# A change to a kernel

A Trainium2 kernel in raw Bass. Each change is traced through the code before it is run; then its result is given, and at the end why.

## The inputs

From the reference program:

~~~python
D_MODEL = 2048
BATCH = 1
SEQ = 256
DEPTH = 2
DEC_BATCH = 8
DEC_SEQ = 8
PAST_LEN = 2048
PAGE_SIZE = 128
N_MIXERS = 2
N_CONV_LAYERS = (DEPTH + 1) // 2
N_MLSTM_LAYERS = DEPTH // 2
CONV_WIDTH = 31
CONV_STATE = CONV_WIDTH - 1
N_HEADS = 8
DV_HEAD = D_MODEL // N_HEADS
DQK_HEAD = DV_HEAD // 2
CHUNK = 64
D_FF = -(-8 * D_MODEL // (3 * 256)) * 256
RMS_EPS = 1e-6
LN_EPS = 1e-5
kernel_name = 'hybrid_conformer_conv_mlstm_decoder_step'
_drawn_inputs = setup_inputs
def setup_inputs(seed: int = 0) -> dict:
    key = jax.random.key(seed)
    ks = iter(jax.random.split(key, 40))
    def nrm(shape, scale):
        return scale * jax.random.normal(next(ks), shape, jnp.float32)
    D = D_MODEL
    NC, NM = N_CONV_LAYERS, N_MLSTM_LAYERS
    HK = N_HEADS * DQK_HEAD
    HV = N_HEADS * DV_HEAD
    return {
        'x_prompt': nrm((BATCH, SEQ, D), 1.0),
        'x_sample': nrm((DEC_BATCH, DEC_SEQ, D), 1.0),
        'cache_conv': nrm((NC, DEC_BATCH, CONV_STATE, D), 0.5),
        'state_C': nrm((NM, DEC_BATCH, N_HEADS, DQK_HEAD, DV_HEAD), 0.3),
        'state_n': nrm((NM, DEC_BATCH, N_HEADS, DQK_HEAD), 0.3),
        'state_m': nrm((NM, DEC_BATCH, N_HEADS), 0.5),
        'conv_w_pw1': nrm((NC, D, 2 * D), D ** -0.5),
        'conv_b_pw1': nrm((NC, 2 * D), 0.02),
        'conv_w_dw': nrm((NC, CONV_WIDTH, D), CONV_WIDTH ** -0.5),
        'conv_b_dw': nrm((NC, D), 0.02),
        'conv_ln_g': 1.0 + nrm((NC, D), 0.05),
        'conv_ln_b': nrm((NC, D), 0.02),
        'conv_w_pw2': nrm((NC, D, D), D ** -0.5),
        'conv_b_pw2': nrm((NC, D), 0.02),
        'mlstm_w_q': nrm((NM, D, HK), D ** -0.5),
        'mlstm_w_k': nrm((NM, D, HK), D ** -0.5),
        'mlstm_w_v': nrm((NM, D, HV), D ** -0.5),
        'mlstm_w_o': nrm((NM, D, HV), D ** -0.5),
        'mlstm_w_i': nrm((NM, D, N_HEADS), D ** -0.5),
        'mlstm_b_i': -3.0 + nrm((NM, N_HEADS), 0.1),
        'mlstm_w_f': nrm((NM, D, N_HEADS), D ** -0.5),
        'mlstm_b_f': 3.0 + nrm((NM, N_HEADS), 0.1),
        'mlstm_g_norm': 1.0 + nrm((NM, HV), 0.05),
        'mlstm_w_out': nrm((NM, HV, D), HV ** -0.5),
        'ffn_w_gate': nrm((DEPTH, D, D_FF), D ** -0.5),
        'ffn_w_up': nrm((DEPTH, D, D_FF), D ** -0.5),
        'ffn_w_down': nrm((DEPTH, D_FF, D), D_FF ** -0.5),
        'norm_mix_pre': 1.0 + nrm((DEPTH, D), 0.05),
        'norm_mix_post': 1.0 + nrm((DEPTH, D), 0.05),
        'norm_ffn_pre': 1.0 + nrm((DEPTH, D), 0.05),
        'norm_ffn_post': 1.0 + nrm((DEPTH, D), 0.05),
    }
def setup_inputs(seed=0):
    import zlib
    import numpy as np
    out = dict(_drawn_inputs(seed))
    spreads = {}
    factors = {}
    for name, (base, spread) in spreads.items():
        noise = np.random.default_rng([zlib.crc32(name.encode()), seed]).standard_normal(out[name].shape)
        drawn = base * np.exp(spread * noise) if base else spread * noise
        out[name] = __import__('jax').numpy.asarray(drawn.astype(out[name].dtype))
    for name, factor in factors.items():
        out[name] = (out[name] * factor).astype(out[name].dtype)
    return out
~~~

## The kernel

This version passes the check below. Parts that the changes do not touch are left out, as marked.

~~~python
from contextlib import ExitStack
import concourse.bass as bass
from concourse import mybir
ALU = mybir.AluOpType
ACT = mybir.ActivationFunctionType
F32 = mybir.dt.float32
F32R = mybir.dt.float32r
P = 128
BIG = -1.0e30
AHEAD = 3
SLOTS = 4
BANKS = 4
class Phase:
    def __init__(self, name, units, groups, dmas):
        self.name, self.units, self.groups, self.dmas = name, units, groups, dmas
# ... lines 16 to 19 left out
    order = [Phase("pw1", C // 2, C // 2, 2), Phase("pw2", C // 2, C // 4, 2), *ups(0),
             Phase("qkv", C // 2, H, 3), Phase("o", C // 2, C // 4, 3), Phase("out", C // 2, C // 4, 2), *ups(1)]
    unit = group = landed = 0
    for p in order:
        p.unit0, p.group0, p.landed0 = unit, group, landed
# ... lines 25 to 41 left out
):
    _, TP, D = x_prompt.shape
    B, L, _ = x_sample.shape
    TS = B * L
    T = TP + TS
    C = D // P
    _, _, H, DK, DV = state_C.shape
    W = conv_w_dw.shape[1]
    TAIL = W - 1
# ... lines 51 to 56 left out
    UNSPLIT = ph["pw1"].units * ph["pw1"].groups
# ... lines 58 to 60 left out
    up_first = {"up0a": 0, "up0b": segs[0] // 2, "up1a": FC // 2, "up1b": FC // 2 + segs[0] // 2}
    seg_of = {"a": 0, "b": segs[0]}
    sq_no = {"pw2": 0, "down0b": 1, "out": 2, "down1b": 3}
    sq_preps = ["pw1", "up0a", "qkv", "up1a"]
    posts = ["up0a", "qkv", "up1a", "end"]
    POST_K = [3, 5, 7, 9]
# ... lines 67 to 72 stand in the diff
            return ctx.enter_context(nc.semaphore(name))
        at = [(nc.sbuf_base + 63) // 64 * 64]
        def sb(name, shape, dt=F32, place=None):
            size = 4
            for n in shape[1:]:
                size *= n
            where = at[0] if place is None else place[0]
            nxt = (where + size + 31) // 32 * 32
            if place is None:
                at[0] = nxt
            else:
                place[0] = nxt
            return nc.alloc_sbuf_tensor_at(name, list(shape), dt, offset=where)
        x = sb("x", [P, C, T])
        xh = sb("xh", [P, C, T], F32R)
        xl_at = at[0]
        xl = sb("xl", [P, C, T], F32R)
        xg = sb("xg", [P, C, T], place=[at[0] - 2 * C * T * 4])
        assert at[0] % 32 == 0 and (C * T * 4) % 32 == 0
# ... lines 92 to 99 stand in the diff
        shared_end = at[0]
        vrows = sb("vrows", [P, 2, P])
        n_wdw = W * C
        vcol = sb("vcol", [P, 2 * P + n_wdw])
        ident = sb("ident", [P, P])
        ones = sb("ones", [P, P])
        eps = sb("eps", [P, 2])
        rx = sb("rx", [P, T])
        rp = sb("rp", [P, T])
        root = sb("root", [P, T])
        sq = sb("sq", [P, 2, 2, T])
        acc = sb("acc", [P, T])
        accA = sb("accA", [P, T])
        accB = sb("accB", [P, T])
        acc2 = sb("acc2", [P, 2, T], place=[at[0] - 2 * T * 4])
        tA = sb("tA", [P, 2, T])
        tB_at = at[0]
        tB = sb("tB", [P, 2, T])
# ... lines 118 to 120 left out
        m0 = sb("m0", [H, B])
        mask_p = sb("mask_p", [P, TP])
        mask_s = sb("mask_s", [TS, TS])
        seg = sb("seg", [TS, B])
        assert at[0] <= nc.sbuf_usable_end, at[0]
        here = [shared_at]
# ... lines 127 to 140 stand in the diff
        WIN, LANES, WSLOTS = TAIL + L, TP // L + B, 3
        u_win = pair("u_win", WSLOTS, WIN * LANES)
        assert spare[0] <= xl_at + C * T * 4
        assert here[0] <= shared_end
        here = [shared_at]
        cell = lambda name, shape: sb(name, shape, place=here)
# ... lines 147 to 170 left out
        here = [shared_at]
# ... lines 172 to 177 left out
        here = [shared_at]
        y_rows = sb("y_rows", [P, 3, D], place=here)
        PS = ctx.enter_context(nc.psum_tensor("PS", [P, 8, 512], F32))
# ... lines 181 to 195 left out
        def vec(name, c, n=1):
            return vcol[:, bass.ds(c + v_at[name], n)]
        raw_in = [sem(f"raw_in{s}") for s in range(SLOTS)]
        hi_done, lo_done, units_used = sem("hi_done"), sem("lo_done"), sem("units_used")
        bank_done = sem("bank_done")
        banks_read = sem("banks_read")
        x_in = [sem("x_in0"), sem("x_in1")]
        vec_in, wdw_in, cache_in, gates_in, C0_in = (sem(n) for n in ("vec_in", "wdw_in", "cache_in", "gates_in", "C0_in"))
        consts_ready, vec_turned, vec_ready = sem("consts_ready"), sem("vec_turned"), sem("vec_ready")
        x_turned, cache_turned, cache_ready = sem("x_turned"), sem("cache_turned"), sem("cache_ready")
        prep_scaled, prep_front, prep_act = sem("prep_scaled"), sem("prep_front"), sem("prep_act")
        prep_sq, prep_hi, prep_lo, prep_sum = sem("prep_sq"), sem("prep_hi"), sem("prep_lo"), sem("prep_sum")
        pair_sum = sem("pair_sum")
        stat_sum, stat_root, stat_inv, ln_step = sem("stat_sum"), sem("stat_root"), sem("stat_inv"), sem("ln_step")
        sums_clear = sem("sums_clear")
        br_out, br_sq, br_acc = sem("br_out"), sem("br_sq"), sem("br_acc")
# ... lines 212 to 217 stand in the diff
        masks_ready, w_if_ready = sem("masks_ready"), sem("w_if_ready")
        head_rows, tables, scores, kv_turned = sem("head_rows"), sem("tables"), sem("scores"), sem("kv_turned")
        decay_in, decay_exp, qw_ready, qn_ready = sem("decay_in"), sem("decay_exp"), sem("qw_ready"), sem("qn_ready")
        kw_ready, kw_seq_ready, v_ready, prob_ready = sem("kw_ready"), sem("kw_seq_ready"), sem("v_ready"), sem("prob_ready")
        den_done, den_abs, den_max, den_inv, num_done = (sem(n) for n in ("den_done", "den_abs", "den_max", "den_inv", "num_done"))
        inter_done, inter_ready = sem("inter_done"), sem("inter_ready")
        hq_ready, hq_sq, hq_sum, hq_ln, hq_rs, hn_ready = (
            sem(n) for n in ("hq_ready", "hq_sq", "hq_sum", "hq_ln", "hq_rs", "hn_ready"))
        Cp_done, Cp_read, Cs_done, C_new, n_scaled, n_done = (
            sem(n) for n in ("Cp_done", "Cp_read", "Cs_done", "C_new", "n_scaled", "n_done"))
        o_gate = sem("o_gate")
        C_out, Cp_out, m_out, n_turned, n_copied, y_turned, y_copied, y_out, stored = (
            sem(n) for n in ("C_out", "Cp_out", "m_out", "n_turned", "n_copied", "y_turned", "y_copied", "y_out", "stored"))
        def landed(phase, k, s):
            return phase.landed0 + 16 * phase.dmas * (k + 1)
        def bank_of(group):
            return (group % 2) * BANKS
        def wait_bank(eng, p, g, m):
            if m < BANKS - 1:
                eng.wait_ge(bank_done, g * 3 + (3 * p.group0 + m + 1))
            else:
# ... lines 239 to 244 stand in the diff
            return g * 3 + sq_no[p.name] * 3 * (C // BANKS)
        def weight_dmas(p, g, j, slot):
            pair = lambda ap: ap.rearrange("(k p) n -> p k n", p=P)
            rows2 = lambda w, first: pair(w)[:, first:first + 2, :]
            half = BANKS // 2 * P
            if p.name == "pw1":
                w = rows2(conv_w_pw1[0], 2 * j)
# ... lines 252 to 261 left out
            else:
                w, first = {"pw2": (conv_w_pw2[0], 0), "o": (mlstm_w_o[0], 0), "out": (mlstm_w_out[0], 0)}.get(
# ... lines 264 to 273 left out
        def _(sp):
            for k in range(2):
                cols = slice(k * D // 2, (k + 1) * D // 2)
                for t in range(2):
                    sp.dma_start(x_rows[:, t, cols], x_prompt[0, t * P:(t + 1) * P, cols]).then_inc(x_in[k], 16)
                sp.dma_start(x_rows2[:, cols], x_sample.rearrange("b t d -> (b t) d")[:, cols]).then_inc(x_in[k], 16)
                if k == 0:
                    sp.wait_ge(vec_in, 16 * len(vec_dmas))
            def load(p, g, j, k_in_phase, n):
                slot = j % SLOTS if p.units % SLOTS == 0 else k_in_phase % SLOTS
                if p is ph["pw1"] or isinstance(n, int) and n < UNSPLIT + SLOTS:
                    if not isinstance(n, int) or n >= SLOTS:
# ... lines 286 to 292 stand in the diff
                first = 0
                if p.name in ("pw1", "pw2"):
# ... lines 295 to 304 stand in the diff
                for t in range(2):
                    sp.dma_start(y_prompt[0, t * P:(t + 1) * P, cols], y_rows[:, t, cols]).then_inc(y_out, 16)
                sp.dma_start(y_sample.rearrange("b t d -> (b t) d")[:, cols], y_rows[0:TS, 2, cols]).then_inc(y_out, 16)
            sp.wait_ge(y_out, 16 * 3 * (C // 4))
        @block.gpsimd
        def _(pool):
            g = nc.gpsimd
            g.memset(ident[:, :], 0.0).then_inc(consts_ready, 1)
# ... lines 313 to 350 left out
            last = g.affine_select(out=seg[:, :], in_=seg[:, :], compare_op=ALU.is_ge, fill=0.0, base=L - 1,
                                   pattern=[[L, B]], channel_multiplier=-1)
            last.then_inc(masks_ready, 1)
            pool.wait_ge(stat_root, 2)
            g.memset(accA[:, :], 0.0).then_inc(conv_sum, 1)
            g.memset(accB[:, :], 0.0).then_inc(conv_sum, 1)
            def conv_sums(c):
                pool.wait_ge(conv_sq, c + 1)
# ... lines 359 to 370 stand in the diff
            g.memset(keep_row[:, :], 1.0)
            g.memset(cut_row[:, :], 0.0).then_inc(masks_ready, 1)
            pool.wait_ge(masks_ready, 4)
            g.memset(keep_row[:, 0:1], 0.0)
            g.memset(keep_row[:, TP:T:L], 0.0)
            g.memset(cut_row[:, 0:1], BIG)
            g.memset(cut_row[:, TP:T:L], BIG).then_inc(masks_ready, 1)
            pool.wait_ge(row_dve, M_STEPS)
            with nc.allow_non_contiguous_dma(reason="64 stabilisers"):
                pool.dma_start(m_prompt.rearrange("l b h -> h (l b)"), m_row[:, TP - 1:TP]).then_inc(m_out, 16)
# ... lines 381 to 401 left out
        def window(p, w, split, before):
            fixed = isinstance(w, int)
            for j in range(p.units):
                for f in before.get(j, []):
                    f()
                k = j + AHEAD
                if p is ph["pw1"] and not (fixed and w * p.units + k >= UNSPLIT):
                    continue
                if fixed:
                    u = w * p.units + k
                    q, r = p, u
                    if u >= p.units * p.groups:
                        if p.name not in follows:
                            continue
                        q, r = follows[p.name], u - p.units * p.groups
                    split(q, r // SLOTS, (q.unit0 + r) % SLOTS, q.unit0 + r)
                else:
                    split(p, w * (p.units // SLOTS) + k // SLOTS, k % SLOTS, w * p.units + (p.unit0 + k))
            for f in before.get(p.units, []):
                f()
        @block.scalar
        def _(act):
            s = nc.scalar
            def split(p, quad, slot, n):
                act.wait_ge(raw_in[slot], landed(p, quad, slot))
                if not isinstance(n, int) or n >= UNSPLIT + SLOTS:
                    act.wait_ge(units_used, n - (SLOTS - 1))
                s.activation(hi[:, slot, :, :], raw[:, slot, :, :], ACT.Copy).then_inc(hi_done, 1)
            def stat(k, *pieces):
                act.wait_ge(stat_sum, k)
                for src, dst in pieces:
                    last = s.activation(dst, src, ACT.Sqrt, bias=eps[:, 0:1], scale=1.0 / D)
                    last.then_inc(stat_root, 1)
            def squares(p, local, group):
                b = bank_of(group)
                for m in range(BANKS):
                    chunk = local * BANKS + m
                    written = br_out if m < BANKS - 1 else banks_read
                    if p.name in ("pw2", "out"):
                        wait_bank(act, p, local, m)
                        if p.name == "pw2":
                            ins = s.activation(branch[:, chunk, :], PS[:, b + m, 0:T], ACT.Identity, bias=vec("b_pw2", chunk))
                        else:
                            ins = s.activation(branch[:, chunk, :], PS[:, b + m, 0:T], ACT.Copy)
# ... lines 446 to 449 left out
            def plain_out(p, local, group):
                wait_bank(act, p, local, BANKS - 1)
                b = bank_of(group)
                s.activation(branch[:, bass.ds(local * BANKS, BANKS), :], PS[:, bass.ds(b, BANKS), 0:T],
                             ACT.Copy).then_inc(banks_read, 1)
            def up_first_half(e):
                act.wait_ge(up_gate, e + 1)
                s.activation(tA[:, :, :], tA[:, :, :], ACT.Silu).then_inc(up_silu, 1)
            def up_second_half(e, chunk):
                act.wait_ge(up_prod, e + 1)
                s.activation(hh[:, bass.ds(chunk, 2), :], tB[:, :, :], ACT.Copy).then_inc(up_hi, 1)
            def glu(local):
                act.wait_ge(glu_in, local + 1)
# ... lines 463 to 479 stand in the diff
                    act.wait_ge(conv_step, conv_done(c))
                    if c >= 2:
                        act.wait_ge(conv_sum, 2 * c)
                    s.activation(sq[:, 0, i, :], branch[:, c, :], ACT.Square).then_inc(conv_sq, 1)
            def prep_square(name, j):
                if name != "pw1":
# ... lines 486 to 492 left out
            def prep(name, j):
                q = C // 2 * prep_no[name] + j
                if name in ("pw1", "up0a", "qkv", "up1a"):
                    layer_norm = {"pw1": "mix_pre0", "up0a": "ffn_pre0", "qkv": "mix_pre1", "up1a": "ffn_pre1"}[name]
                    act.wait_ge(prep_front, q + 1)
                    for c in (2 * j, 2 * j + 1):
                        last = s.activation((xg if name == "pw1" else xh)[:, c, :], x[:, c, :], ACT.Copy,
                                            scale=vec(layer_norm, c))
# ... lines 501 to 518 left out
            def preps(name, then=()):
                out = {j: [lambda j=j: prep(name, j)] for j in range(C // 2)}
                out[C // 2] = list(then)
                return out
# ... lines 523 to 534 left out
            first = ph["pw1"]
            def cache_turn(j):
                act.wait_ge(cache_turned, j + 1)
                for i in range(2):
                    last = s.activation(u_smp[:, 2 * j + i, :, 0:TAIL], PS[:, 4 + j % 4, i * B * TAIL:(i + 1) * B * TAIL].rearrange(
                        "p (b t) -> p b t", b=B), ACT.Copy)
                last.then_inc(cache_ready, 1)
            before = preps("pw1", [lambda: stat_rx(1, 0)])
            for j in range(C // 2):
# ... lines 544 to 575 stand in the diff
            def ffn(l, k_stat, prev):
                a, da, b, db = (ph[f"{n}{l}{s_}"] for s_ in "ab" for n in ("up", "down"))
                before = preps(f"up{l}a")
                bank = BANKS * ((a.group0 - 1) % 2)
                before[0] = [lambda: squares(prev, prev.groups - 1, a.group0 - 1),
                             lambda: stat(k_stat, (PS[:, bank, 0:T], root[:, :]))] + before[0]
                window(a, 0, split, before)
# ... lines 583 to 670 left out
        def _(dve):
            v = nc.vector
            done = [None]
            def split(p, quad, slot, n):
                dve.wait_ge(hi_done, n + (1 - UNSPLIT))
                v.tensor_tensor(lo[:, slot, :, :], raw[:, slot, :, :], hi[:, slot, :, :].bitcast(F32),
                                ALU.subtract).then_inc(lo_done, 1)
                done[0] = n + (1 - UNSPLIT)
            def fence():
                dve.wait_ge(lo_done, done[0])
            def wide(t, n=2):
                return t[:, :].rearrange("p (a t) -> p a t", a=1).broadcast_to([P, n, T])
# ... lines 683 to 695 left out
            def clear_acc():
                fence()
                v.memset(acc[:, :], 0.0).then_inc(br_acc, 1)
            def inverse(k, dst, src=None):
                dve.wait_ge(stat_root, ROOTS[k])
                v.reciprocal(dst[:, :], root[:, :]).then_inc(stat_inv, 1)
                dve.wait_ge(stat_inv, k)
# ... lines 703 to 723 left out
            def glu_out_part(local):
                for i in range(2):
                    c = local * 2 + i
                    dve.wait_ge(glu_sig, local * 2 + (i + 1))
                    v.scalar_tensor_tensor(out=u_prm[:, c, TAIL:TAIL + TP], in0=tA[:, i, 0:TP], scalar=vec("b_pw1", c),
                                           in1=tB[:, i, 0:TP], op0=ALU.add, op1=ALU.mult)
                    last = v.scalar_tensor_tensor(
# ... lines 731 to 734 left out
            def conv_taps(local, taps):
                if taps[0] == 0:
                    dve.wait_ge(u_laid, 2 * local + 2)
                for j in taps:
                    for i in range(2):
                        c = local * 2 + i
                        out, u = branch[:, c, :], u_win[:, c % WSLOTS, j * LANES:j * LANES + T]
                        w_j = vec("w_dw", c + j * C)
                        if j == 0:
                            v.tensor_scalar(out, u, w_j, vec("b_dw", c), ALU.mult, ALU.add).then_inc(conv_step, 1)
                        else:
                            dve.wait_ge(conv_step, local * (2 * W) + (2 * (j - 1) + i + 2))
# ... lines 747 to 752 stand in the diff
                glu_in_part(local, local)
# ... lines 754 to 759 stand in the diff
                if name == "pw1":
                    for c in (2 * j, 2 * j + 1):
                        dve.wait_ge(x_turned, c + 1)
                        last = v.tensor_copy(x[:, c, :], PS[:, 4 + c % 4, 0:T])
                    last.then_inc(prep_front, 1)
                elif name in ("up0a", "qkv", "up1a", "end"):
                    post = {"up0a": "mix_post0", "qkv": "ffn_post0", "up1a": "mix_post1", "end": "ffn_post1"}[name]
                    k = posts.index(name)
                    for n in ((0, 1) if j == 0 else (j + 1,) if j + 1 < C // 2 else ()):
                        pair = slice(2 * n, 2 * n + 2)
                        v.tensor_tensor(branch[:, pair, :], branch[:, pair, :], wide(rp), ALU.mult).then_inc(prep_scaled, 1)
                    dve.wait_ge(prep_scaled, C // 2 * k + j + 1)
                    for c in (2 * j, 2 * j + 1):
                        last = v.scalar_tensor_tensor(out=x[:, c, :], in0=branch[:, c, :], scalar=vec(post, c),
# ... lines 774 to 780 stand in the diff
                    dve.wait_ge(o_gate, j // 2 + 1)
                    v.tensor_tensor(hn[:, two, :], hn[:, two, :], branch[:, two, :], ALU.mult).then_inc(prep_front, 1)
            def pair_add(name, j):
                k = C // 2 * (sq_preps.index(name) - 1) + j
                dve.wait_ge(prep_sq, k + C // 2 + 1)
                if j == 0:
                    v.tensor_copy(acc2[:, :, :], sq[:, 0, :, :]).then_inc(pair_sum, 1)
# ... lines 788 to 790 left out
            def prep_back_part(name, j):
                k = C // 2 * prep_no[name] + j
                dve.wait_ge(prep_hi, k + 1)
                two = slice(2 * j, 2 * j + 2)
                if name in ("pw2", "out"):
                    src = sq[:, j % 2, :, :] if name == "pw2" else hn[:, two, :]
                    v.tensor_tensor(xl[:, two, :], src, xh[:, two, :].bitcast(F32), ALU.subtract).then_inc(prep_lo, 1)
                else:
                    pre = {"pw1": "mix_pre0", "up0a": "ffn_pre0", "qkv": "mix_pre1", "up1a": "ffn_pre1"}[name]
                    for c in (2 * j, 2 * j + 1):
                        last = v.scalar_tensor_tensor(out=xl[:, c, :], in0=x[:, c, :], scalar=vec(pre, c),
                                                      in1=xh[:, c, :].bitcast(F32), op0=ALU.mult, op1=ALU.subtract)
                    last.then_inc(prep_lo, 1)
            def preps(name, first=(), then=()):
                n = C // 2
                out = {j: [lambda j=j: prep_back_part(name, j)] if name != "pw1" else [] for j in range(n)}
                if name != "pw1":
                    for j in range(n):
                        out[max(0, j - 1)].insert(0 if j == 0 else len(out[j - 1]), lambda j=j: prep_front_part(name, j))
                if name == "qkv":
                    for j in range(n):
                        out.setdefault(j + 1, []).append(lambda j=j: pair_add(name, j))
                out[0] = list(first) + out[0]
                out[n] = out.get(n, []) + list(then)
                return out
# ... lines 816 to 821 left out
            first = ph["pw1"]
# ... lines 823 to 825 left out
            dve.wait_ge(vec_ready, 2)
            def zero_past():
                dve.wait_ge(x_turned, C)
                v.memset(u_prm[:, :, 0:TAIL], 0.0).then_inc(conv_step, 1)
            window(first, 0, split, preps("pw1", then=[zero_past, lambda: inverse(1, rx)]))
            p = first
# ... lines 832 to 856 stand in the diff
                with dve.Fori(start, p.groups - 1) as w:
                    done[0] = w * p.units + (p.unit0 + AHEAD - UNSPLIT)
                    window(p, w, split, make(w))
                w = p.groups - 1
                done[0] = w * p.units + (p.unit0 + AHEAD - UNSPLIT)
                window(p, w, split, make(w))
            looped(p, lambda w: squares_window(p, w))
            def ffn(l, k_inv, prev):
# ... lines 865 to 867 left out
                for up, down in ((a, da), (b, db)):
                    e0 = up_first[up.name]
                    def up_window(w):
                        group, e = w + (up.group0 - 1), w + (e0 - 1)
# ... lines 872 to 1044 left out
        def _(pe):
# ... lines 1046 to 1067 left out
            def group(p, g, before=None, single=False, rep=0):
                before = before or {}
                glob = g + p.group0
                rhs = (hh, hl) if p.name[:4] == "down" else (xh, xl)
                b = 0 if single else bank_of(glob)
                if not isinstance(g, int) or glob >= 2:
                    pe.wait_ge(banks_read, glob if single else glob - 1)
                for j in range(p.units):
                    for f in before.get(j, []):
                        f()
                    u = rep * p.units + j
                    n = g * p.units + (p.unit0 + j)
                    unit(p, b, j, u % SLOTS, g * (p.units // SLOTS) + j // SLOTS, n, *rhs)
                for f in before.get(p.units, []):
                    f()
            def phase(p, first=None, single=False):
                start = 0
                if first is not None:
                    group(p, 0, first, single)
                    start = 1
                with pe.Fori(start, p.groups) as g:
                    group(p, g, None, single)
            def sum_over_features(out, src, **kw_):
                return mm(out, ones[:, :], src, skip_group_check=True, **kw_)
# ... lines 1092 to 1113 left out
            def prep_windows(name, then=()):
                out = {j: [lambda j=j: wait_preps(name, j)] for j in range(C // 2)}
                out[C // 2] = list(then)
                return out
# ... lines 1118 to 1132 left out
            for k in range(4):
                n = min(P, n_wdw - k * P)
                ins = turn(PS[:, 1, k * P:k * P + n], wdw_rows[0:n, k, :], ident[0:n, 0:n])
            ins.then_inc(vec_turned, 1)
            def cache_turn(j):
# ... lines 1138 to 1142 left out
                half = B // 2 * TAIL
                for i in range(2):
                    c = 2 * j + i
                    for r in range(2):
                        ins = turn(PS[:, 4 + j % 4, (2 * i + r) * half:(2 * i + r + 1) * half], cache_rows[:, r, c * P:(c + 1) * P],
                                   ident[0:half, 0:half])
                ins.then_inc(cache_turned, 1)
            p = ph["pw1"]
            before = prep_windows("pw1", [lambda: stat_rx("pw1", 0)])
            for j in range(C // 2):
                before[j].append(lambda j=j: cache_turn(j))
            pe.wait_ge(vec_ready, 2)
# ... lines 1155 to 1181 stand in the diff
                group(a, 0, prep_windows(f"up{l}a"))
                group(a, 1, {C // 4 + 1: [lambda: stat_rx(f"up{l}a", a.group0)]})
                with pe.Fori(2, a.groups) as g:
                    group(a, g)
                def wait_h(up, j):
                    pe.wait_ge(h_ready, up_first[up.name] + j + 1)
                group(da, 0, {j: [lambda j=j: wait_h(a, j)] for j in range(da.units)})
# ... lines 1189 to 1197 left out
            def gates(j):
                if j == 0:
                    pe.wait_ge(w_if_ready, 2)
                for c in (2 * j, 2 * j + 1):
                    ins = mm(PS[0:40, 6, 0:T], w_if[:, c, :], x[:, c, :], start=(c == 0), stop=(c == C - 1), skip_group_check=True)
# ... lines 1203 to 1318 left out
    nl, _, tail, _ = inputs["cache_conv"].shape
# ... lines 1320 to 1335 left out
~~~

## The check

Each version is built for the chip and then run in the instruction-level simulator with its race detector on. The run must end, and the outputs must be finite and agree with the reference within bounds. A version can fail by a data race, a semaphore race, a deadlock, NaN or inf, wrong values, a read of memory that it has not written, or a refusal by the build. The simulator fills memory that was never written with NaN and refuses most reads of bytes that still belong to an earlier tile.

## Change 1, to the kernel above

~~~diff
--- before.py
+++ after.py
@@ -67,6 +67,7 @@
     ROOTS = [0, 2, 3, 4, 6, 7, 9, 10, 12, 13]
     LN_VAR = 3
     M_STEPS = 10
+    PE_TAPS = [8, 20]
     ctx = ExitStack()
     with ctx:
         def sem(name):
@@ -92,8 +93,12 @@
         branch_at = [at[0]]
         branch = sb("branch", [P, C, T])
         raw = sb("raw", [P, SLOTS, 2, 512])
+        hi_at = at[0]
         hi = sb("hi", [P, SLOTS, 2, 512], F32R)
+        lo_at = at[0]
         lo = sb("lo", [P, SLOTS, 2, 512], F32R)
+        diags_a = sb("diags_a", [P, 16, P], place=[hi_at + SLOTS * 1024 * 2])
+        diags_b = sb("diags_b", [P, 16, P], place=[lo_at + SLOTS * 1024 * 2])
         shared_at = at[0]
         hh = sb("hh", [P, segs[0], T], F32R)
         hl = sb("hl", [P, segs[0], T], F32R)
@@ -127,14 +132,16 @@
         u_smp = sb("u_smp", [P, C, B, TAIL + L], place=here)
         u_rows_at = here[0]
         cache_rows = sb("cache_rows", [B // 2 * TAIL, 2, D], place=here)
-        u_rows = sb("u_rows", [TS, 2, D], place=[u_rows_at])
+        u_spare = [u_rows_at]
+        u_rows = sb("u_rows", [TS + TAIL, D], place=u_spare)
+        u_new = sb("u_new", [P, C, TS + TAIL], place=u_spare)
+        assert u_spare[0] <= here[0]
         u_prm_at = here[0]
         u_prm = sb("u_prm", [P, C, TAIL + TP], place=here)
         x_rows2 = sb("x_rows2", [TS, D], place=[u_prm_at])
         assert here[0] <= shared_end
         x_rows = sb("x_rows", [P, 2, D], place=[branch_at[0]])
         wdw_rows = sb("wdw_rows", [P, 4, P], place=here)
-        u_new = sb("u_new", [P, C, TS], place=here)
         assert here[0] <= shared_end
         spare = [xl_at]
         pair = lambda name, *shape: sb(name, [P, *shape], place=spare)
@@ -212,6 +219,9 @@
         up_gate, up_silu, up_prod, up_hi, h_ready = (sem(n) for n in ("up_gate", "up_silu", "up_prod", "up_hi", "h_ready"))
         glu_in, glu_sig, u_laid, conv_step, conv_sq, conv_sum = (
             sem(n) for n in ("glu_in", "glu_sig", "u_laid", "conv_step", "conv_sq", "conv_sum"))
+        diag_ready, tail_u, tail_mm, tail_step, tail_out = (
+            sem(n) for n in ("diag_ready", "tail_u", "tail_mm", "tail_step", "tail_out"))
+        mean_sum, mean_sq = sem("mean_sum"), sem("mean_sq")
         u_packed, u_turned, u_copied, u_out = sem("u_packed"), sem("u_turned"), sem("u_copied"), sem("u_out")
         gate_mm, row_dve, row_act, row_turned, row_cols, n0_turned = (
             sem(n) for n in ("gate_mm", "row_dve", "row_act", "row_turned", "row_cols", "n0_turned"))
@@ -239,6 +249,17 @@
                 eng.wait_ge(units_used, g * p.units + (p.unit0 + p.units))
         def conv_done(c):
             return (c // 2) * (2 * W) + (2 * W + c % 2)
+        def diag(d):
+            return (diags_a if d < 16 else diags_b)[:, d % 16, :]
+        def tail_taps(i):
+            first = sum(PE_TAPS[:i])
+            return [(first + n, W - PE_TAPS[i] + n) for n in range(PE_TAPS[i])]
+        def tail_weights(j, slot):
+            quads = raw[:, slot, :, :].rearrange("p k (r n) -> p (k r) n", r=2)
+            w = conv_w_pw1[0].rearrange("(k p) n -> p k n", p=P)[:, 4 * (j % 4):4 * (j % 4) + 4, :]
+            col = (C - 2 + j // 4) * P
+            yield quads[:, :, 0:P], w[:, :, col:col + P]
+            yield quads[:, :, P:2 * P], w[:, :, D + col:D + col + P]
         def acc_count(p, g, m):
             return g * BANKS + (sq_no[p.name] * (C + 1) + 1 + m)
         def out_count(p, g):
@@ -286,7 +307,7 @@
                         sp.wait_ge(units_used, n - (SLOTS - 1))
                 else:
                     sp.wait_ge(lo_done, n - (SLOTS - 1 + UNSPLIT))
-                for dst, src in weight_dmas(p, g, j, slot):
+                for dst, src in (tail_weights(j, slot) if isinstance(g, str) else weight_dmas(p, g, j, slot)):
                     sp.dma_start(dst, src).then_inc(raw_in[slot], 16)
             for p in phases:
                 per = 1 if p.units % SLOTS == 0 else 2
@@ -295,10 +316,13 @@
                     for j in range(p.units):
                         load(p, 0, j, j, p.unit0 + j)
                     first = 1
-                with sp.Fori(first, p.groups // per) as it:
+                with sp.Fori(first, p.groups // per - (p.name == "pw1")) as it:
                     for r in range(per):
                         for j in range(p.units):
                             load(p, it * per + r, j, r * p.units + j, it * (per * p.units) + (p.unit0 + r * p.units + j))
+                if p.name == "pw1":
+                    for j in range(p.units):
+                        load(p, "tail", j, j, UNSPLIT - p.units + j)
             for k in range(C // 4):
                 cols = slice(512 * k, 512 * (k + 1))
                 sp.wait_ge(y_copied, 3 * (k + 1))
@@ -359,12 +383,12 @@
                 pool.wait_ge(conv_sum, 2 * c + 2)
                 g.tensor_tensor(accA[:, :], accA[:, :], branch[:, c, :], ALU.add).then_inc(conv_sum, 1)
                 g.tensor_tensor(accB[:, :], accB[:, :], sq[:, 0, c % 2, :], ALU.add).then_inc(conv_sum, 1)
-            for c in range(C):
+            for c in range(C - 2):
                 conv_sums(c)
-            pool.wait_ge(u_copied, 2 * C // 4)
+            pool.wait_ge(u_copied, C // 4)
             for b in range(B):
-                pool.dma_start(conv_sample[0, b, TAIL - L:TAIL, :], u_rows[b * L:(b + 1) * L, 0, :]).then_inc(u_out, 16)
-            pool.dma_start(conv_prompt[0, 0, :, :], u_rows[0:TAIL, 1, :]).then_inc(u_out, 16)
+                pool.dma_start(conv_sample[0, b, TAIL - L:TAIL, :], u_rows[b * L:(b + 1) * L, :]).then_inc(u_out, 16)
+            pool.dma_start(conv_prompt[0, 0, :, :], u_rows[TS:TS + TAIL, :]).then_inc(u_out, 16)
             pool.wait_ge(prep_front, C // 2 * prep_no["qkv"] + 1)
             pool.dma_start(C0[:, :, :], state_C[0, :, 0, :, :].rearrange("b k v -> k b v")).then_inc(C0_in, 16)
             g.memset(qw_seq[:, :, :], 0.0)
@@ -463,17 +487,29 @@
                 for i in range(2):
                     s.activation(tB[:, i, :], tB[:, i, :], ACT.Sigmoid,
                                  bias=vec("b_pw1", local * 2 + (C + i))).then_inc(glu_sig, 1)
+            def glu_one(i):
+                act.wait_ge(glu_in, C // 2 + i)
+                s.activation(tB[:, i, :], tB[:, i, :], ACT.Sigmoid, bias=vec("b_pw1", 2 * C - 2 + i)).then_inc(glu_sig, 1)
+            def lay_window(c):
+                if c >= WSLOTS:
+                    act.wait_ge(conv_step, conv_done(c - WSLOTS))
+                grid = u_win[:, c % WSLOTS, :].rearrange("p (t l) -> p t l", l=LANES)
+                past = bass.AP(tensor=u_prm, offset=c * (TAIL + TP), ap=[[C * (TAIL + TP), P], [1, WIN], [L, TP // L]])
+                s.activation(grid[:, :, 0:TP // L], past, ACT.Copy)
+                s.activation(grid[:, :, TP // L:LANES], u_smp[:, c, :, :].rearrange("p b t -> p t b"),
+                             ACT.Copy).then_inc(u_laid, 1)
             def lay_windows(local):
                 act.wait_ge(banks_read, local + 1)
                 for i in range(2):
-                    c = local * 2 + i
-                    if c >= WSLOTS:
-                        act.wait_ge(conv_step, conv_done(c - WSLOTS))
-                    grid = u_win[:, c % WSLOTS, :].rearrange("p (t l) -> p t l", l=LANES)
-                    past = bass.AP(tensor=u_prm, offset=c * (TAIL + TP), ap=[[C * (TAIL + TP), P], [1, WIN], [L, TP // L]])
-                    s.activation(grid[:, :, 0:TP // L], past, ACT.Copy)
-                    s.activation(grid[:, :, TP // L:LANES], u_smp[:, c, :, :].rearrange("p b t -> p t b"),
-                                 ACT.Copy).then_inc(u_laid, 1)
+                    lay_window(local * 2 + i)
+            def lay_diags():
+                for i in range(2):
+                    for d, j in tail_taps(i):
+                        s.activation(diag(d), ident[:, :], ACT.Copy, scale=vec("w_dw", C - 2 + i + j * C)).then_inc(diag_ready, 1)
+            def tail_square(i):
+                act.wait_ge(tail_out, i + 1)
+                act.wait_ge(conv_sum, 2 * (C - 2 + i))
+                s.activation(sq[:, 0, i, :], branch[:, C - 2 + i, :], ACT.Square).then_inc(conv_sq, 1)
             def conv_squares(local):
                 for i in range(2):
                     c = local * 2 + i
@@ -544,32 +580,42 @@
                 before[j].append(lambda j=j: cache_turn(j))
             window(first, 0, split, before)
             p = first
-            for w in range(1, p.groups - 1):
+            for w in range(1, p.groups):
                 glu(w - 1)
                 lay_windows(w - 1)
                 if w > 1:
                     conv_squares(w - 2)
-            w = p.groups - 1
-            window(p, w, split, {0: [lambda: glu(w - 1), lambda: lay_windows(w - 1), lambda: conv_squares(w - 2)]})
+                if w == p.groups - 2:
+                    lay_diags()
             p = ph["pw2"]
-            def u_copies():
-                act.wait_ge(banks_read, p.group0)
-                for b in range(B):
-                    last = s.activation(u_new[:, :, b * L:(b + 1) * L], u_smp[:, :, b, TAIL:TAIL + L], ACT.Copy)
-                last.then_inc(u_packed, 1)
-                for half in range(2):
-                    for k in range(C // 4):
-                        act.wait_ge(u_turned, half * (C // 4) + k + 1)
-                        n = TS if half == 0 else TAIL
-                        bank = (k + BANKS * (1 - half) + BANKS * (p.group0 % 2)) % 8
-                        s.activation(u_rows[0:n, half, 512 * k:512 * (k + 1)], PS[0:n, bank, :], ACT.Copy).then_inc(u_copied, 1)
-            def ln_root():
-                act.wait_ge(ln_step, LN_VAR)
-                s.activation(root[:, :], root[:, :], ACT.Sqrt, bias=eps[:, 1:2]).then_inc(stat_root, 1)
+            glu_one(0)
+            act.wait_ge(tail_u, 1)
+            lay_window(C - 2)
+            for j in range(2):
+                split(p, 0, j, p.unit0 + j)
+            conv_squares(first.groups - 2)
+            glu_one(1)
+            act.wait_ge(banks_read, first.groups)
+            lay_window(C - 1)
+            for b in range(B):
+                s.activation(u_new[:, :, b * L:(b + 1) * L], u_smp[:, :, b, TAIL:TAIL + L], ACT.Copy)
+            s.activation(u_new[:, :, TS:TS + TAIL], u_prm[:, :, TP:TP + TAIL], ACT.Copy).then_inc(u_packed, 1)
+            tail_square(0)
+            tail_square(1)
+            act.wait_ge(mean_sum, 1)
+            s.activation(tA[:, 1, :], PS[:, 2, 0:T], ACT.Square, scale=1.0 / D).then_inc(mean_sq, 1)
+            act.wait_ge(ln_step, LN_VAR)
+            s.activation(root[:, :], root[:, :], ACT.Sqrt, bias=eps[:, 1:2]).then_inc(stat_root, 1)
+            def u_copy(k):
+                act.wait_ge(u_turned, k + 1)
+                s.activation(u_rows[:, 512 * k:512 * (k + 1)], PS[0:TS + TAIL, 4 + k, :], ACT.Copy).then_inc(u_copied, 1)
+            def split_third():
+                act.wait_ge(tail_mm, 2)
+                split(p, 0, 2, p.unit0 + 2)
             before = preps("pw2")
-            before[0] = [lambda: glu(first.groups - 1), lambda: lay_windows(first.groups - 1),
-                         lambda: conv_squares(first.groups - 2), u_copies,
-                         lambda: conv_squares(first.groups - 1), ln_root] + before[0]
+            before[0] = before[0] + [split_third]
+            for k in range(C // 4):
+                before[k + 1] = before[k + 1] + [lambda k=k: u_copy(k)]
             window(p, 0, split, before)
             for w in range(1, p.groups):
                 window(p, w, split, {0: [lambda: squares(p, w - 1, w + (p.group0 - 1))]})
@@ -747,6 +793,55 @@
                             v.scalar_tensor_tensor(out=out, in0=u, scalar=w_j, in1=out, op0=ALU.mult,
                                                    op1=ALU.add).then_inc(conv_step, 1)
             LATE = 5
+            def tail_glu_in(i):
+                dve.wait_ge(units_used, UNSPLIT - 4 * (1 - i))
+                v.tensor_tensor(tA[:, i, :], PS[:, BANKS + 2 * i, 0:T], rx[:, :], ALU.mult)
+                v.tensor_tensor(tB[:, i, :], PS[:, BANKS + 2 * i + 1, 0:T], rx[:, :], ALU.mult).then_inc(glu_in, 1)
+            def tail_glu_out(i):
+                c = C - 2 + i
+                dve.wait_ge(glu_sig, c + 1)
+                v.scalar_tensor_tensor(out=u_prm[:, c, TAIL:TAIL + TP], in0=tA[:, i, 0:TP], scalar=vec("b_pw1", c),
+                                       in1=tB[:, i, 0:TP], op0=ALU.add, op1=ALU.mult)
+                last = v.scalar_tensor_tensor(
+                    out=u_smp[:, c, :, TAIL:TAIL + L], in0=tA[:, i, TP:T].rearrange("p (b t) -> p b t", b=B),
+                    scalar=vec("b_pw1", c), in1=tB[:, i, TP:T].rearrange("p (b t) -> p b t", b=B),
+                    op0=ALU.add, op1=ALU.mult)
+                last.then_inc(banks_read if i else tail_u, 1)
+            def tail_tap(i, j):
+                c = C - 2 + i
+                out, u = branch[:, c, :], u_win[:, c % WSLOTS, j * LANES:j * LANES + T]
+                if j == 0:
+                    dve.wait_ge(u_laid, c + 1)
+                    v.tensor_scalar(out, u, vec("w_dw", c), vec("b_dw", c), ALU.mult, ALU.add).then_inc(tail_step, 1)
+                else:
+                    dve.wait_ge(tail_step, i * (W - PE_TAPS[0]) + j)
+                    v.scalar_tensor_tensor(out=out, in0=u, scalar=vec("w_dw", c + j * C), in1=out, op0=ALU.mult,
+                                           op1=ALU.add).then_inc(tail_step, 1)
+            def tail_join(i):
+                c = C - 2 + i
+                dve.wait_ge(tail_mm, i + 1)
+                dve.wait_ge(tail_step, i * (W - PE_TAPS[0]) + W - PE_TAPS[i])
+                v.tensor_tensor(branch[:, c, :], branch[:, c, :], PS[:, i, 0:T], ALU.add).then_inc(tail_out, 1)
+            def conv_tail():
+                g = C // 2 - 1
+                conv_taps(g - 1, range(0, W - LATE))
+                tail_glu_in(0)
+                conv_taps(g - 1, range(W - LATE, W - LATE + 1))
+                tail_glu_out(0)
+                conv_taps(g - 1, range(W - LATE + 1, W))
+                taps = W - PE_TAPS[0]
+                for j in range(2):
+                    tail_tap(0, j)
+                tail_glu_in(1)
+                for j in range(2, 5):
+                    tail_tap(0, j)
+                tail_glu_out(1)
+                for j in range(5, taps):
+                    tail_tap(0, j)
+                for j in range(W - PE_TAPS[1]):
+                    tail_tap(1, j)
+                tail_join(0)
+                tail_join(1)
             def conv_group(local):
                 if local:
                     conv_taps(local - 1, range(0, W - LATE))
@@ -754,6 +849,9 @@
                 glu_out_part(local)
                 if local:
                     conv_taps(local - 1, range(W - LATE, W))
+            def less_mean(j):
+                two = slice(2 * j, 2 * j + 2)
+                v.tensor_tensor(branch[:, two, :], branch[:, two, :], wide(tA[:, 0, :]), ALU.subtract).then_inc(ln_step, 1)
             def prep_front_part(name, j):
                 q = C // 2 * prep_no[name] + j
                 two = slice(2 * j, 2 * j + 2)
@@ -774,7 +872,8 @@
                                                       in1=x[:, c, :], op0=ALU.mult, op1=ALU.add)
                     last.then_inc(prep_front, 1)
                 elif name == "pw2":
-                    v.tensor_tensor(branch[:, two, :], branch[:, two, :], wide(tA[:, 0, :]), ALU.subtract).then_inc(ln_step, 1)
+                    if j:
+                        less_mean(j)
                     dve.wait_ge(ln_step, LN_VAR + j + 1)
                     v.tensor_tensor(branch[:, two, :], branch[:, two, :], wide(rp), ALU.mult).then_inc(prep_front, 1)
                 elif name == "out":
@@ -832,25 +931,24 @@
             dve.wait_ge(cache_ready, C // 2)
             for w in range(1, p.groups):
                 conv_group(w - 1)
-            w = p.groups - 1
+            conv_tail()
             done[0] = None
-            window(p, w, split, {})
             p = ph["pw2"]
-            def last_conv():
-                g = first.groups - 1
-                conv_group(g)
-                conv_taps(g, range(W))
-            def ln_stats():
-                b = BANKS * ((p.group0 - 1) % 2)
-                dve.wait_ge(stat_sum, 2)
-                v.tensor_scalar(tA[:, 0, :], PS[:, b, 0:T], 1.0 / D, None, ALU.mult).then_inc(ln_step, 1)
-                dve.wait_ge(ln_step, 1)
-                v.tensor_tensor(tA[:, 1, :], tA[:, 0, :], tA[:, 0, :], ALU.mult).then_inc(ln_step, 1)
-                dve.wait_ge(ln_step, 2)
-                v.scalar_tensor_tensor(out=root[:, :], in0=PS[:, b + 1, 0:T], scalar=1.0 / D, in1=tA[:, 1, :],
-                                       op0=ALU.mult, op1=ALU.subtract).then_inc(ln_step, 1)
-                inverse(2, rp)
-            window(p, 0, split, preps("pw2", first=[last_conv, ln_stats], then=[lambda: clear_acc()]))
+            split(p, 0, 0, p.unit0)
+            dve.wait_ge(mean_sum, 1)
+            v.tensor_scalar(tA[:, 0, :], PS[:, 2, 0:T], 1.0 / D, None, ALU.mult).then_inc(ln_step, 1)
+            dve.wait_ge(stat_sum, 2)
+            dve.wait_ge(mean_sq, 1)
+            dve.wait_ge(ln_step, 1)
+            v.scalar_tensor_tensor(out=root[:, :], in0=PS[:, 3, 0:T], scalar=1.0 / D, in1=tA[:, 1, :],
+                                   op0=ALU.mult, op1=ALU.subtract).then_inc(ln_step, LN_VAR - 1)
+            less_mean(0)
+            inverse(2, rp)
+            before = preps("pw2", then=[lambda: clear_acc()])
+            before[0] = [lambda: prep_front_part("pw2", 0), lambda: split(p, 0, 1, p.unit0 + 1),
+                         lambda: prep_front_part("pw2", 1), lambda: prep_back_part("pw2", 0),
+                         lambda: split(p, 0, 2, p.unit0 + 2)]
+            window(p, 0, split, before)
             def squares_window(p, w):
                 return {0: [lambda: add_squares(p, w - 1)]}
             def looped(p, make, start=1):
@@ -1155,27 +1253,53 @@
             group(p, 0, before)
             pe.wait_ge(cache_ready, C // 2)
             group(p, 1)
-            with pe.Fori(2, p.groups) as g:
+            with pe.Fori(2, p.groups - 1) as g:
                 group(p, g)
+            g = p.groups - 1
+            pe.wait_ge(banks_read, g - 1)
+            for j in range(p.units):
+                slot, half = j % SLOTS, j // 4
+                pe.wait_ge(raw_in[slot], landed(p, g * 2 + half, slot))
+                quads = raw[:, slot, :, :].rearrange("p k (r n) -> p (k r) n", r=2)
+                for m in range(2):
+                    for kk in range(4):
+                        k = 4 * (j % 4) + kk
+                        ins = mm(PS[:, BANKS + 2 * half + m, 0:T], quads[:, kk, m * P:(m + 1) * P], xg[:, k, :],
+                                 start=k == 0, stop=k == C - 1, skip_group_check=True)
+                    if j == p.units - 1 and m == 0:
+                        ins.then_inc(bank_done, BANKS - 1)
+                ins.then_inc(units_used, 1)
             p = ph["pw2"]
+            pe.wait_ge(banks_read, p.group0 - 1)
+            pe.wait_ge(diag_ready, sum(PE_TAPS))
+            for i in range(2):
+                c = C - 2 + i
+                pe.wait_ge(u_laid, c + 1)
+                for d, j in tail_taps(i):
+                    ins = mm(PS[:, i, 0:T], diag(d), u_win[:, c % WSLOTS, j * LANES:j * LANES + T],
+                             start=j == W - PE_TAPS[i], stop=j == W - 1, skip_group_check=True)
+                ins.then_inc(tail_mm, 1)
+            pe.wait_ge(conv_sum, 2 * (C - 2) + 2)
+            sum_over_features(PS[:, 2, 0:T], accA[:, :], start=True, stop=False)
+            sum_over_features(PS[:, 3, 0:T], accB[:, :], start=True, stop=False)
+            pe.wait_ge(tail_out, 1)
+            sum_over_features(PS[:, 2, 0:T], branch[:, C - 2, :], start=False, stop=False)
+            pe.wait_ge(conv_sq, C - 1)
+            sum_over_features(PS[:, 3, 0:T], sq[:, 0, 0, :], start=False, stop=False)
+            pe.wait_ge(tail_out, 2)
+            sum_over_features(PS[:, 2, 0:T], branch[:, C - 1, :], start=False, stop=True).then_inc(mean_sum, 1)
+            pe.wait_ge(conv_sq, C)
+            sum_over_features(PS[:, 3, 0:T], sq[:, 0, 1, :], start=False, stop=True).then_inc(stat_sum, 1)
             pe.wait_ge(banks_read, p.group0)
             pe.wait_ge(u_packed, 1)
-            for half in range(2):
-                for k in range(C // 4):
-                    bank = (k + BANKS * (1 - half) + BANKS * (p.group0 % 2)) % 8
-                    for i in range(4):
-                        c = 4 * k + i
-                        if half == 0:
-                            ins = turn(PS[0:TS, bank, i * P:(i + 1) * P], u_new[:, c, :], ident[:, :])
-                        else:
-                            ins = turn(PS[0:TAIL, bank, i * P:(i + 1) * P], u_prm[:, c, TP:TP + TAIL], ident[:, :])
-                    ins.then_inc(u_turned, 1)
-            pe.wait_ge(conv_sum, 2 * C + 2)
-            pe.wait_ge(u_copied, C // 2)
-            b = BANKS * ((p.group0 - 1) % 2)
-            sum_over_features(PS[:, b, 0:T], accA[:, :], start=True, stop=True)
-            sum_over_features(PS[:, b + 1, 0:T], accB[:, :], start=True, stop=True).then_inc(stat_sum, 1)
-            phase(p, prep_windows("pw2"))
+            for k in range(C // 4):
+                for i in range(4):
+                    ins = turn(PS[0:TS + TAIL, 4 + k, i * P:(i + 1) * P], u_new[:, 4 * k + i, :], ident[:, :])
+                ins.then_inc(u_turned, 1)
+            group(p, 0, prep_windows("pw2"))
+            pe.wait_ge(u_copied, C // 4)
+            with pe.Fori(1, p.groups) as g:
+                group(p, g)
             def ffn(l, no):
                 a, da, b_, db = (ph[f"{n}{l}{s_}"] for s_ in "ab" for n in ("up", "down"))
                 stat_post(no, a.group0)
~~~

### Trace

1. Hunks in order.
- `PE_TAPS = [8, 20]`.
- `diags_a`/`diags_b` are laid over `hi`/`lo`.
- `u_rows` becomes [94, D] with `u_new` behind it.
- Seven semaphores are added, plus the helpers `diag`, `tail_taps` and `tail_weights`.
- SP loads the last pw1 group through `tail_weights`.
- Pool sums 14 chunks and waits for four `u_copied`.
- ACT gets `glu_one`, `lay_window`, `lay_diags`, `tail_square` and a new schedule.
- DVE gets `conv_tail`, `less_mean` and inline layer-norm statistics.
- PE gets a chunk-ordered last pw1 group (banks 4-7), diagonal matmuls (banks 0, 1), sums (banks 2, 3) and transposes (banks 4-7).

2. Space. C=16, T=320. `hi` has 16384 bytes; `SLOTS * 1024 * 2` is 8192, so `diags_a` covers slots 2 and 3 exactly, and `diags_b` does the same in `lo`. `u_rows` takes 8192 bytes and `u_new` 16*94*4=6016, together 14208 against the 16384 of `cache_rows`. The assert holds. `cache_turned` is awaited by ACT long before it writes `u_new`.

3. Weight loads. `UNSPLIT`=64. SP runs groups 1..6 in the loop, then tail units n=56..63. `quads` is [P,4,256], and k-stride 512 with r-stride 256 merges. Units j=0..3 bring rows 4*(j%4).. for column chunk 14, j=4..7 for chunk 15, with the gate at D+col. There are two DMAs per unit, as `dmas`=2 says. PE waits `landed(p, g * 2 + half, slot)`: k=14, then 15, which is the seventh and eighth pair per slot. pw2 units 64..67 wait for `units_used` 61..64, each the previous user of that slot.

4. PE tail matmuls. `banks_read` 6 frees banks 4-7 from group 5. Chunk 14 goes to banks 4 (value) and 5 (gate), chunk 15 to 6 and 7. Each bank starts at k=0 and stops at k=15. `bank_done` jumps by 3, so pw2 still begins from 24. Is a step of 3, or the `LN_VAR - 1`=2 on `ln_step`, legal? The Trainium skill's overview says compute semaphores increment by 1; it gives no encoding limit, and a DMA uses 16. This stays a modest risk of a build refusal.

5. Gate path. `glu_in` stands at 7 after locals 0..6; the tail makes 8 and 9, and `glu_one(i)` waits 8+i. DVE reads banks 4 and 5 at `units_used` 60 while PE writes 6 and 7, separate banks. `glu_sig` 15 and 16 match c+1. The last output of i=1 brings `banks_read` to 8; i=0 raises `tail_u`.

6. Windows. c=14 uses slot 2 and waits for `conv_done(11)`=373; c=15 uses slot 0 and waits for `conv_done(12)`=434. Its source is ready by `banks_read` 8. `u_laid` reaches 15, then 16, as both DVE and PE await. PE reads slots 2 and 0. `u_win` lies over `xl`, whose first new write follows `tail_join(1)` and so `tail_mm` 2.

7. Taps. i=0: DVE does 0..22, PE d=0..7 with taps 23..30. i=1: DVE 0..10, PE d=8..27 with taps 11..30. Every tap appears once. `start` at 23 and 11, `stop` at 30. `tail_step` waits: j for i=0, 23+j for i=1, joins at 23 and 34. The window order of columns is the same for PE and DVE. Bias enters once, at DVE tap 0.

8. Could a split overwrite the diagonals? ACT splits units 0 and 1 early, into slots 0 and 1. Slot 2 has `act.wait_ge(tail_mm, 2)` in `split_third`, and slot 3 comes later in the window. DVE's `lo` slot 2 waits for `hi_done` 3, so it follows too. `lay_diags` at w=6 touches slots that pw1 never splits. Closed.

9. Sums. Pool ends with `conv_sum` 2+28=30, which is PE's `2 * (C - 2) + 2`. `tail_square` waits 28 and 30, the counts after c=12 and c=13 were added, so the `sq` halves are free. `conv_sq` reaches 15 and 16 in PE's order. Chunks 14 and 15 enter banks 2 and 3 directly.

10. Cycle hunt. ACT: `glu_one(0)`, window 14, splits 0 and 1, squares 12 and 13, `glu_one(1)`, window 15. DVE finishes taps of 12 and 13 before needing `u_laid` 15, and reaches `tail_glu_in(1)` after two taps of chunk 14. ACT's squares need only those finished taps and Pool; SP needs only `units_used`. PE's `u_laid` 16 depends on none of PE's later work. No cycle.

11. Mean. Both ACT (`Square` of `PS[:, 2, 0:T]`) and DVE (`tensor_scalar` of the same) are released by `mean_sum` 1, and nothing orders one against the other. The skill's PSUM page counts read against read by two engines in one bank and quadrant as a collision on silicon. There is no write in the pair, so values are unaffected unless the check models read-read conflicts. DVE first runs `split(p, 0, 0)`, which may or may not keep the two reads apart. This is the largest exposure.

12. Variance. `tA[:, 1]` = (sum/D)^2, and DVE waits `mean_sq` and `stat_sum` 2. `ln_step` goes 1, then 3, then `less_mean(0)` makes 4, and the front part waits LN_VAR+1=4; j=1 gives 5. ACT's root waits 3, reachable only by the variance. `branch` 0 and 1 are rewritten after `stat_sum`, past PE's and Pool's reads.

13. Reuse of banks 0-3 by pw2 group 0: the waits of `prep_windows("pw2")` precede unit 0. Their body is left out, but prepared data descends from `prep_front`, then `rp`, the root, `ln_step` 3 and `mean_sq`. Banks 0 and 1 are covered by `tail_out` 2.

14. DVE `before[0]`: front 0, split 1, front 1, back 0, split 2. ACT runs `prep("pw2", 0)` and then the third split. Back 0 needs `prep_hi` 9, which ACT gives before the third split. Parts 2 onward keep their places, and `clear_acc` stays at key 8.

15. Conv state. `u_new` holds 64 sample rows and 30 prompt rows; transposes give [94,128] in banks 4-7 after `banks_read` 8. Each copy reads a finished bank, and PE waits `u_copied` 4 before group 1. Pool waits 4 and stores rows 0..63 and 64..93. The DMA count stays at nine.

16. Counts, banks and aliases agree. The forecast is a pass. The riskiest new access is the split over the diagonals, closed by `act.wait_ge(tail_mm, 2)`. Left over are the unordered double read of bank 2, which would show as B, and the increments above 1, which would show as H.

Verdict before the run: it passes the check (chance of passing: 70 in 100).

### Result

The version failed with a data race.

~~~text
PsumBankConflict: PSUM bank conflict (core 0): Activation READ(PS) and the earlier DVE READ(PS) both use PSUM bank 2, partitions 0-31, and nothing orders them: the earlier instruction is DVE instruction #542 and engine Activation is only synchronized with DVE instructions through #540.
Prior Instruction I-5657 : DVE TensorScalarPtr wait:S[mean_sum]>=1 out=[dt.float32@tA_74_set:[[640, 128], [1, 320]]] in=[dt.float32@PS_set+1024:[[4096, 128], [1, 320]], 0.00048828125] op0=AluOpType.mult reverse0=False op1=AluOpType.bypass reverse1=False apply_transpose=False is_tensor_scalar_addr=False is_scalar_tensor_tensor=False is_tensor_tensor_scan=False negate_second_output=False  update:S[ln_step]++1
Current Instruction I-2502 : ACT Activation wait:S[mean_sum]>=1 out=[dt.float32@tA_74_set+320:[[640, 128], [1, 320]]] in=[dt.float32@PS_set+1024:[[4096, 128], [1, 320]], 0, 0.00048828125, 0] func=ActivationFunctionType.Square  update:S[mean_sq]++1
~~~

## Trying a fix

Step 11 found it: DVE #542, the `tensor_scalar` of `PS[:, 2, 0:T]`, and the Activation `Square` I-2502 both wait only for `mean_sum` 1 and read bank 2. DVE's update of `ln_step` to 1 already marks its read complete, so ACT can wait for that.

~~~diff
--- before.py
+++ after.py
@@ -603,5 +603,5 @@
             tail_square(0)
             tail_square(1)
-            act.wait_ge(mean_sum, 1)
+            act.wait_ge(ln_step, 1)
             s.activation(tA[:, 1, :], PS[:, 2, 0:T], ACT.Square, scale=1.0 / D).then_inc(mean_sq, 1)
             act.wait_ge(ln_step, LN_VAR)
~~~

`ln_step` 1 puts ACT's read after DVE's, and through DVE after PE's writes. DVE raises it without needing `mean_sq`, and its next increment of 2 follows `mean_sq`, so the wait adds neither a cycle nor a semaphore race. No count or space changes. DVE's later read is in bank 3. The remaining risk is a fault in the left-out lines or a later one that this message hid. Chance of passing: 84 in 100.

The patched version passed the check.

The run confirms that an order between the two reads was the only thing the check still wanted; the patched version was not run on a chip. The patch cures the fault: ACT still squares from bank 2, now after DVE's read has completed. It gives up the chance that the two reads run at once or that ACT's comes first. The move of the square to ACT and the rest of the change stay, and the printed code shows no second place to mend.

## Why change 1 failed

The rule is that two engines may not use one PSUM bank in the same 32-partition quadrant unless something orders them, reads against reads included. The message applies it, and the Trainium skill's PSUM page agrees. A semaphore that releases both engines orders neither against the other.

A run on a chip could go wrong as well. The same page reports status 1004 and wrong data for overlapping ScalarE and VectorE reads. Whether these two reads would overlap in a given execution was not measured. The earlier kernel computed this square on DVE from `tA`, with no ACT read of the sum in PSUM.

The trace in hindsight. Step 11 named the exact pair and found no order between them, then discounted it: "There is no write in the pair, so values are unaffected unless the check models read-read conflicts". The first half is false by the PSUM page that the step cites, since colliding reads mostly return wrong data. The second half left open whether the check models such conflicts; it does, and counts them as a data race. The remark that `split(p, 0, 0)` may keep the reads apart concerns timing, and timing orders nothing. Step 16 then forecast a pass and said that the banks agree. It also named the split over the diagonals as the riskiest new access, although that access was ordered and step 11 had already called the double read the largest exposure.

Step 3 also miscounts. `landed` with k=14 and 15 stands for the fifteenth and sixteenth load of a slot, not "the seventh and eighth pair"; the waits themselves are right. The build refusal that step 4 held possible did not occur: this version was built and run, and the patched version keeps `LN_VAR - 1` and `BANKS - 1`.

To carry over. When a change moves part of a computation to another engine, check whether both engines now read the same PSUM bank and whether anything orders the two reads; one shared wait does not. Without an order between them, two reads in the same bank and quadrant are already a conflict.
